# A change to a kernel

A Trainium2 kernel in raw Bass. Each change is traced through the code before it is run; then its result is given, and at the end why.

## The inputs

From the reference program:

~~~python
D_MODEL = 1024
BATCH = 1
SEQ = 512
DEPTH = 1
DEC_BATCH = 8
DEC_SEQ = 1
PAST_LEN = 4096
PAGE_SIZE = 128
N_META = 16
MIX_WIDTH = D_MODEL
SSM_WIDTH = MIX_WIDTH // 2
CONV_WIDTH = MIX_WIDTH - SSM_WIDTH
SSM_GROUP_CH = 16
SSM_GROUPS = SSM_WIDTH // SSM_GROUP_CH
SSM_STATE = 64
CONV_HEADS = 8
CONV_HEAD_DIM = CONV_WIDTH // CONV_HEADS
CONV_K = 3
N_EXPERTS = 32
TOP_K = 4
D_FF = D_MODEL
SWIGLU_LIMIT = 7.0
SWIGLU_ALPHA = 1.702
MOE_BLOCK = 128
EPS = 1e-5
DT_MIN = 1e-3
DT_MAX = 1e-1
kernel_name = "hymba_s5_shortconv_moe_step"
~~~

The reference program's inputs, by name, type and shape:

~~~text
x_prompt: float32 [1, 512, 1024]
x_sample: float32 [8, 1, 1024]
state_ssm_re: float32 [1, 8, 32, 64]
state_ssm_im: float32 [1, 8, 32, 64]
state_conv: float32 [1, 8, 2, 512]
meta_tokens: float32 [16, 1024]
norm_mix: float32 [1, 1024]
w_in: float32 [1, 1024, 2048]
ssm_a_re: float32 [1, 32, 64]
ssm_a_im: float32 [1, 32, 64]
ssm_log_dt: float32 [1, 32]
ssm_b_re: float32 [1, 32, 64, 16]
ssm_b_im: float32 [1, 32, 64, 16]
ssm_c_re: float32 [1, 32, 16, 64]
ssm_c_im: float32 [1, 32, 16, 64]
ssm_d: float32 [1, 512]
w_glu: float32 [1, 512, 512]
b_glu: float32 [1, 512]
conv_w: float32 [1, 3, 512]
norm_out_ssm: float32 [1, 512]
norm_out_conv: float32 [1, 512]
w_out: float32 [1, 1024, 1024]
norm_ffn: float32 [1, 1024]
w_router: float32 [1, 1024, 32]
b_router: float32 [1, 32]
w_gate_up: float32 [1, 32, 1024, 2048]
b_gate_up: float32 [1, 32, 2048]
w_down: float32 [1, 32, 1024, 1024]
b_down: float32 [1, 32, 1024]
norm_final: float32 [1024]
~~~

## The kernel

This version passes the check below. Parts that the changes do not touch are left out, as marked.

~~~python
import math
from contextlib import ExitStack
import concourse.bass as bass
from concourse import mybir
F32 = mybir.dt.float32
F32R = mybir.dt.float32r
BF16 = mybir.dt.bfloat16
I32 = mybir.dt.int32
U32 = mybir.dt.uint32
ALU = mybir.AluOpType
ACT = mybir.ActivationFunctionType
AX_X = mybir.AxisListType.X
P = 128
D = 1024
KD = D // P
NMETA, SEQ, NDEC = 16, 512, 8
NPROMPT = NMETA + SEQ
TOK = NPROMPT + NDEC
NT = (TOK + P - 1) // P
LAST = TOK - (NT - 1) * P
W = 512
MT = W // P
# ... lines 23 to 29 left out
E = 32
TOPK = 4
FF = D
# ... lines 33 to 35 left out
GROUP = 4
NOVER = ((TOK * TOPK + E * (P - 1)) // P - E + GROUP) // GROUP * GROUP
UNITS = 24
LOADS = 8
SLOTS = 6
MISS = 4096.0
HALF = 264
REST = TOK - HALF
def rows(i):
    return P if i < NT - 1 else LAST
# ... lines 46 to 49 left out
    done(nc.vector.tensor_scalar(t, t, -0.5, 1.5, ALU.mult, ALU.add))
    return nc.vector.tensor_tensor(r, r, t, ALU.mult)
def hybrid_step(nc, a, out):
# ... lines 53 to 59 stand in the diff
            return stack.enter_context(nc.sbuf_tensor(name, shape, dt))
        def sem(name):
            return ctx.enter_context(nc.semaphore(name))
        bank = [ctx.enter_context(nc.psum_tensor(f"bank{i}", [P, 512], F32)) for i in range(8)]
        keep = {
            "x": sb(ctx, "x", [P, NT, D]),
            "ident": sb(ctx, "ident", [P, P]),
            "ones": sb(ctx, "ones_col", [P, 1]),
            "conv_ss": sb(ctx, "conv_ss", [P, NT]),
                "ring_lo": sb(ctx, "ring_lo", [P, 16, 1024]),
        }
        with ExitStack() as st:
            mid = {
                "ymix": sb(st, "ymix", [P, MT, TOK]),
                "cmix": sb(st, "cmix", [P, MT, TOK]),
                "w_out": sb(st, "w_out", [P, KD, D]),
            }
            with ExitStack() as s1:
                mixer(nc, a, out, scratch, s1, sb, sem, bank, keep, mid)
            with ExitStack() as s2:
                tables = loop_tables(s2, sb)
                with ExitStack() as s3:
                    router(nc, a, scratch, s3, sb, sem, bank, keep, mid, tables)
                landed = keep["landed"]
                experts(nc, a, scratch, s2, sb, sem, bank, keep, mid, tables, landed)
        with ExitStack() as s4:
            combine(nc, a, out, scratch, s4, sb, sem, keep)
def mixer(nc, a, out, scratch, stack, sb, sem, bank, keep, mid):
    def buf(name, shape, dt=F32):
        return sb(stack, name, shape, dt)
    x, ident = keep["x"], keep["ident"]
    pcol = buf("pcol", [P, 36])
    flat = keep["ring_lo"][:, :, :].rearrange("p a b -> p (a b)")
# ... lines 93 to 110 left out
    hT = buf("hT", [P, KD, TOK])
    hflat = hT[:, :, :].rearrange("p k t -> p (k t)")
    csq = hflat[:, MT * TOK:2 * MT * TOK]
# ... lines 114 to 117 left out
    zg = buf("zg", [P, MT, TOK + 2])
# ... lines 119 to 121 left out
    xs = [xs0[:, 0:D], ublk_flat[:, 0:D]]
    junk = ublk_flat[:, D:2 * D]
# ... lines 124 to 135 left out
    tmp = buf("tmp", [P, 2 * TOK])
# ... lines 137 to 141 left out
    cbl = ublk_flat[0:2 * NDEC, 2 * D:2 * D + W]
    cbt = buf("cbt", [P, MT, 2 * NDEC])
    crow = ct[:, :, :, :].rearrange("p r g h -> p (r g h)")[0:2 + NDEC, :]
    ones = keep["ones"][:, :]
# ... lines 146 to 148 left out
    names = ("ident cleared prow_in prow_psum pcol a_in dt_exp arow a_psum par exps b_in c_in c_psum ct "
             "s0_psum s0_done cb_in cb_psum cbt ss var root rstd xs xT_psum hT proj u_stored u_blk_in apow "
             "p_ready q_ready pt_psum wb k_psum k_sb toep v_psum v "
             "state_in y_psum y_blk yt_psum y_ch st_ready st_psum sttr crow_psum crow "
             "csq gel_in gel_sig y_gelu glu_psum glu_sig out_done cz").split()
    s = {n: sem("m_" + n) for n in names}
    x_in = [sem(f"m_x_in{i}") for i in range(NT)]
    w_in_in = [sem(f"m_w_in{i}") for i in range(4)]
    wglu_in = sem("m_wglu")
    proj_free = [sem("m_proj_free0"), sem("m_proj_free1")]
    dve_step, pool_step = sem("m_dve_step"), sem("m_pool_step")
    keep["wout_in"] = [sem("wout_in0"), sem("wout_in1")]
    keep["x_again"] = sem("x_again")
# ... lines 162 to 165 left out
    block = stack.enter_context(nc.Block())
    @block.sync
    def _(sp):
# ... lines 169 to 185 left out
        sp.dma_start(scratch["u"].rearrange("(m p) t c -> p m (t c)", p=P),
# ... lines 187 to 189 left out
        u_src = scratch["u"].rearrange("(g h) t c -> t h g c", h=GCH)
# ... lines 191 to 200 left out
        for r, (p_out, s_out) in enumerate((("re_p", "re_s"), ("im_p", "im_s"))):
# ... lines 202 to 208 left out
        for b in range(2):
# ... lines 210 to 213 left out
            sp.dma_start(mid["w_out"][:, b * MT:(b + 1) * MT], w_out_src[b]).then_inc(keep["wout_in"][b], 16)
        for i in range(NT - 1):
            load_x(i, keep["x_again"])
        sp.wait_ge(s["out_done"], 7 * 16)
    @block.scalar
    def _(act):
# ... lines 220 to 226 left out
        for i in range(NT):
            n = rows(i)
            act.wait_ge(x_in[i], 32 if i in (0, NT - 1) else 16)
            nc.scalar.activation(junk[0:n], x[0:n, i, :], ACT.Square, accum_out=ss[0:n, i:i + 1]).then_inc(s["ss"], 1)
            act.wait_ge(s["var"], i + 1)
            nc.scalar.activation(ss[0:n, NT + i:NT + i + 1], ss[0:n, i:i + 1], ACT.Sqrt).then_inc(s["root"], 1)
# ... lines 233 to 240 left out
        nc.scalar.activation(sm[:, 1, :], par[:, 2, :], ACT.Exp, scale=float(CH)).then_inc(s["exps"], 1)
        act.wait_ge(s["cleared"], 1)
        for n, m in enumerate(ORDER):
# ... lines 244 to 252 left out
            else:
                dst = zg[:, m - 4, 2:2 + TOK]
                nc.scalar.activation(dst[:, 0:HALF], b0[:, 0:HALF], ACT.Copy)
                nc.scalar.activation(dst[:, HALF:TOK], b1[:, 0:REST], ACT.Copy).then_inc(proj_free[n % 2], 1)
# ... lines 257 to 268 left out
        nc.scalar.activation(csq, mid["cmix"][:, :, :].rearrange("p m t -> p (m t)"), ACT.Square).then_inc(s["csq"], 1)
# ... lines 270 to 288 left out
        act.wait_ge(keep["wout_in"][0], 16)
# ... lines 290 to 297 left out
    def _(pool):
        nc.gpsimd.memset(ident[:], 0.0).then_inc(pool_step, 1)
        pool.wait_ge(pool_step, 1)
        nc.gpsimd.affine_select(out=ident[:], in_=ident[:], compare_op=ALU.not_equal, fill=1.0, base=0,
                                pattern=[[-1, P]], channel_multiplier=1).then_inc(s["ident"], 1)
        for r, n in enumerate(("ssm_b_re", "ssm_b_im")):
            for g2 in range(2):
                pool.dma_start(bt[g2 * NS:(g2 + 1) * NS, r], a[n][0].rearrange("(g a) n h -> a n g h", a=2)[g2]).then_inc(s["b_in"], 16)
        for r, n in enumerate(("ssm_c_re", "ssm_c_im")):
# ... lines 307 to 310 left out
        for r, n in enumerate(("state_ssm_re", "state_ssm_im")):
# ... lines 312 to 323 left out
        steps = pool_step
        n = 1
        for t in range(CH):
            ar = apow[:, 0, t + 1, :].unsqueeze(2).to_broadcast([P, GP, GCH])
            ai = apow[:, 1, t + 1, :].unsqueeze(2).to_broadcast([P, GP, GCH])
# ... lines 329 to 343 left out
    def _(pe):
# ... lines 345 to 347 left out
        def x_transposes(i):
            n = rows(i)
            pe.wait_ge(s["xs"], i + 1)
            if i >= 2:
                pe.wait_ge(s["hT"], 2 * (i - 1))
            for k in range(KD):
                last = nc.tensor.transpose(bank[4 + 2 * (i % 2) + k // 4][:, (k % 4) * P:(k % 4) * P + n],
                                           xs[i % 2][0:n, k * P:(k + 1) * P], ident[0:n, 0:n])
            last.then_inc(s["xT_psum"], 1)
        for i in range(NT):
            x_transposes(i)
# ... lines 359 to 392 left out
        for n, m in enumerate(ORDER):
# ... lines 394 to 396 left out
            for k in range(KD):
                wk = w_in[:, m // 4, k, (m % 4) * P:(m % 4 + 1) * P]
                nc.tensor.matmul(bank[2 * (n % 2)][:, 0:HALF], wk, hT[:, k, 0:HALF], start=(k == 0), stop=(k == KD - 1))
                last = nc.tensor.matmul(bank[2 * (n % 2) + 1][:, 0:REST], wk, hT[:, k, HALF:TOK], start=(k == 0), stop=(k == KD - 1))
# ... lines 401 to 471 left out
        for i in range(NT):
            nc.tensor.matmul(bank[6][0:rows(i), 3 * P + i:3 * P + i + 1], csq[:, i * P:i * P + rows(i)], ones[:, 0:1], start=True, stop=True)
# ... lines 474 to 497 left out
    def _(dve):
        count = [0]
        def done(ins):
            count[0] += 1
            ins.then_inc(dve_step, 1)
            dve.wait_ge(dve_step, count[0])
# ... lines 504 to 520 left out
        nc.vector.memset(ones, 1.0)
        dve.wait_ge(s["pcol"], 1)
        def take_hT(i):
            n = rows(i)
            dve.wait_ge(s["xT_psum"], i + 1)
            for q in range(2):
                tt(hT[:, 4 * q:4 * q + 4, i * P:i * P + n],
                   bank[4 + 2 * (i % 2) + q][:].rearrange("p (k t) -> p k t", k=4)[:, :, 0:n],
                   pcol[:, NM + 4 * q:NM + 4 * q + 4].unsqueeze(2).to_broadcast([P, 4, n]), ALU.mult).then_inc(s["hT"], 1)
        for i in range(NT):
            n = rows(i)
            dve.wait_ge(s["ss"], i + 1)
            ts(ss[0:n, i:i + 1], ss[0:n, i:i + 1], 1.0 / D, ALU.mult, EPS, ALU.add).then_inc(s["var"], 1)
            dve.wait_ge(s["root"], i + 1)
# ... lines 535 to 539 left out
        for j in range(2):
            last = tt(arow[:, 2 + j, :].rearrange("g (a n) -> g a n", a=2), arow[:, j, :].rearrange("g (a n) -> g a n", a=2),
                      dtrow[:].unsqueeze(2).to_broadcast([GP, 2, NS]), ALU.mult)
# ... lines 543 to 550 left out
        c2 = float(math.floor((2 * math.pi - c1) * 2 ** 20) / 2 ** 20)
# ... lines 552 to 587 left out
        for h in (1, 2, 4):
            hi = [apow[:, c, h, :].unsqueeze(1).to_broadcast([P, h, GP]) for c in range(2)]
# ... lines 590 to 597 left out
        while have < NCH:
            n = min(have, NCH - have)
            hi = [rot[:, c, :, have - 1:have].to_broadcast([P, GP, n]) for c in range(2)]
# ... lines 601 to 620 left out
        cmul(bbar[:, 0], bbar[:, 1], cr.unsqueeze(2).to_broadcast([P, GP, GCH]), ci.unsqueeze(2).to_broadcast([P, GP, GCH]),
# ... lines 622 to 639 left out
        done(nc.vector.tensor_copy(rho_v, rho.unsqueeze(2).to_broadcast([P, GP, NCH])))
        nc.vector.memset(rho_v[:, :, 0:1], 0.0).then_inc(s["s0_done"], 1)
        for i in range(CH):
            ar = apow[:, 0, CH - 1 - i, :].unsqueeze(2).to_broadcast([P, GP, GCH])
            ai = apow[:, 1, CH - 1 - i, :].unsqueeze(2).to_broadcast([P, GP, GCH])
# ... lines 645 to 647 left out
        for m in range(MT):
# ... lines 649 to 652 left out
            tt(zg[:, m, 2 + HALF:2 + TOK], zg[:, m, 2 + HALF:2 + TOK], bank[2 * (n % 2) + 1][:, 0:REST], ALU.mult).then_inc(proj_free[n % 2], 1)
# ... lines 654 to 656 left out
            acc, accd = conv[:, 0:NPROMPT], conv[:, NPROMPT:TOK]
            old = cbt[:, m, :].rearrange("p (b k) -> p k b", k=2)
            ts(acc, zg[:, m, 0:NPROMPT], w[0], ALU.mult)
            done(ts(accd, old[:, 0], w[0], ALU.mult))
            stt(acc, zg[:, m, 1:1 + NPROMPT], w[1], acc, ALU.mult, ALU.add)
            done(stt(accd, old[:, 1], w[1], accd, ALU.mult, ALU.add))
            done(stt(conv, zg[:, m, 2:2 + TOK], w[2], conv, ALU.mult, ALU.add))
        def conv_gate_out(m):
# ... lines 665 to 667 left out
            tt(mid["cmix"][:, m, HALF:TOK], mid["cmix"][:, m, HALF:TOK], bank[2 * (n % 2) + 1][:, 0:REST], ALU.mult).then_inc(proj_free[n % 2], 1)
# ... lines 669 to 692 left out
        ab = [apow[:, c, 1, :].unsqueeze(2).to_broadcast([P, GP, NDEC]) for c in range(2)]
# ... lines 694 to 700 left out
        done(tt(csq[:, 0:2 * TOK], csq[:, 0:2 * TOK], csq[:, 2 * TOK:4 * TOK], ALU.add))
        tt(csq[:, 0:TOK], csq[:, 0:TOK], csq[:, TOK:2 * TOK], ALU.add).then_inc(s["csq"], 1)
# ... lines 703 to 708 left out
        nc.vector.tensor_copy(keep["conv_ss"][:, 0:NT - 1], bank[6][:, 3 * P:3 * P + NT - 1])
        nc.vector.tensor_copy(keep["conv_ss"][0:LAST, NT - 1:NT], bank[6][0:LAST, 3 * P + NT - 1:3 * P + NT])
# ... lines 711 to 723 left out
        for m in range(MT):
            dve.wait_ge(s["glu_sig"], 2 * (m + 1))
            tt(mid["ymix"][:, m, 0:NPROMPT].rearrange("p (c t) -> p t c", t=CH), yv[:, m, :, 0:NCH], gel_v(gel)[:, m, :, 0:NCH], ALU.mult)
            tt(mid["ymix"][:, m, NPROMPT:TOK], yv[:, m, 0, DEC0:YC], gel_v(gel)[:, m, 0, DEC0:YC], ALU.mult)
# ... lines 728 to 739 stand in the diff
        src = a["w_gate_up"][0].rearrange("e (p k) n -> e p k n", p=P)[e, :, 2 * j:2 * j + 2, :]
        dst = keep["ring_lo"][:, 4 * j:4 * j + 4, :].rearrange("p (k u) n -> p k (u n)", k=2)
    else:
# ... lines 743 to 746 left out
def router(nc, a, scratch, stack, sb, sem, bank, keep, mid, tb):
    def buf(name, shape, dt=F32):
        return sb(stack, name, shape, dt)
    x, ident = keep["x"], keep["ident"]
    ymix, cmix, w_out = mid["ymix"], mid["cmix"], mid["w_out"]
    sq = buf("sq", [P, MT, TOK])
    gffn = buf("gffn", [P, D])
    hf = buf("hf", [P, 2, D])
# ... lines 755 to 757 left out
    ones = buf("ones", [P, P])
# ... lines 759 to 762 left out
    jk = buf("jk", [P, D], BF16)
    lg = buf("lg", [P, NT, E])
    top = buf("top", [P, NT, 8])
    topi = buf("topi", [P, NT, 8], U32)
    topf = buf("topf", [P, NT, 8])
    iota_i = buf("iota_i", [P, P], I32)
    eqk = buf("eqk", [P, NT, E, TOPK])
    mask = buf("mask", [P, NT, E])
    mask_b = buf("mask_b", [P, NT, E], BF16)
    gate = buf("gate", [P, NT, E])
    gsum = buf("gsum", [P, NT])
    cum = buf("cum", [P, NT, E])
    tokv = buf("tokv", [P, NT])
# ... lines 776 to 783 stand in the diff
    bsrc = (a["b_gate_up"][0], a["b_down"][0])
    bias_src = []
    for h in range(NB):
        lo, hi, split = h * HB, (h + 1) * HB, 2 * FF
        pieces = [(bsrc[0][:, lo:min(hi, split)], 0)] if lo < split else []
        if hi > split:
            pieces.append((bsrc[1][:, max(lo - split, 0):hi - split], max(split - lo, 0)))
        bias_src.append(pieces)
# ... lines 792 to 798 stand in the diff
    TILES = [NT - 1] + list(range(NT - 1))
    block = stack.enter_context(nc.Block())
    @block.sync
    def _(sp):
        sp.dma_start(w_r[:], a["w_router"][0].rearrange("(p k) e -> p k e", p=P)).then_inc(s["wr_in"], 16)
        sp.dma_start(b_r[:], a["b_router"]).then_inc(s["wr_in"], 16)
        sp.dma_start(gffn[:], a["norm_ffn"].to_broadcast([P, D])).then_inc(s["gffn_in"], 16)
        for j in range(4):
            weight_load(sp, a, keep, mid, 0, j).then_inc(keep["landed"][j], 16)
        for q, i in enumerate(TILES):
            if q == NT - 1:
                sp.wait_ge(s["mm"], 2 * NT)
                for j in (4, 5):
# ... lines 812 to 821 stand in the diff
        steps = [0]
        def done(ins):
            steps[0] += 1
            ins.then_inc(s["pool_step"], 1)
            pool.wait_ge(s["pool_step"], steps[0])
        g.iota(iota_i[:], pattern=[[1, P]], base=0, channel_multiplier=0)
        g.iota(tok_i[:], pattern=[[P, NT]], base=0, channel_multiplier=1).then_inc(s["tabs"], 1)
        for h in range(NB):
# ... lines 830 to 834 left out
            if h == 0:
                done(g.memset(tb["pick_row"][:], 0.0))
                for q in range(3):
                    v = tb["pick_row"][q * 32:(q + 1) * 32]
                    done(g.affine_select(out=v, in_=v, compare_op=ALU.not_equal, fill=1.0, base=0,
                                         pattern=[[-1, E]], channel_multiplier=1))
    @block.scalar
    def _(act):
        nc.scalar.activation(sq[:], ymix[:], ACT.Square).then_inc(s["sq"], 1)
        act.wait_ge(s["mix_var"], 1)
        nc.scalar.activation(ssq[:, 0], ssq[:, 2], ACT.Sqrt).then_inc(s["mix_root"], 1)
        for q, i in enumerate(TILES):
            n = rows(i)
            act.wait_ge(s["x_new"], 2 * (q + 1))
            nc.scalar.activation(jk[0:n], x[0:n, i, :], ACT.Square, accum_out=ss2[0:n, 2, i:i + 1]).then_inc(s["xsq"], 1)
# ... lines 850 to 856 left out
        act.wait_ge(s["sub"], NT)
        nc.scalar.activation(gate[:], gate[:], ACT.Exp).then_inc(s["exp"], 1)
    @block.tensor
    def _(pe):
        def ssm_sums():
            pe.wait_ge(s["sq"], 2)
            for i in range(NT):
                last = nc.tensor.matmul(bank[7][0:rows(i), i:i + 1], sq[:, 0, i * P:i * P + rows(i)], keep["ones"][:, 0:1], start=True, stop=True)
            last.then_inc(s["sums"], 1)
        def route(q):
            i, n = TILES[q], rows(TILES[q])
# ... lines 868 to 878 left out
            nc.tensor.matmul(o, ones[0:1, 0:n], b_r[:], start=False, stop=True).then_inc(s["logits"], 1)
        for b in range(2):
            pe.wait_ge(keep["wout_in"][b], 16)
        for q, i in enumerate(TILES):
            n = rows(i)
            for h in range(2):
                if q >= 1:
                    pe.wait_ge(mm_free[h], q)
                for c, src in enumerate((ymix, cmix)):
# ... lines 888 to 899 left out
        pe.wait_ge(s["mask"], NT)
        pe.wait_ge(s["rows"], 1)
# ... lines 902 to 907 left out
        last.then_inc(s["rank_psum"], 1)
    @block.vector
    def _(dve):
        v = nc.vector
        steps = [0]
        def done(ins):
            steps[0] += 1
            ins.then_inc(s["step"], 1)
            dve.wait_ge(s["step"], steps[0])
        def bias_parts(h):
            dve.wait_ge(s["bias_in"], 48 * sum(bias_pieces[0:h + 1]))
            out_b = tb["bias"][:, h * HB:(h + 1) * HB]
# ... lines 920 to 926 left out
        v.memset(ones[:], 1.0)
# ... lines 928 to 931 left out
        dve.wait_ge(s["sq"], 1)
        done(v.tensor_tensor(sq[:, 0:2, :], sq[:, 0:2, :], sq[:, 2:4, :], ALU.add))
        v.tensor_tensor(sq[:, 0, :], sq[:, 0, :], sq[:, 1, :], ALU.add).then_inc(s["sq"], 1)
        dve.wait_ge(s["sums"], 1)
        for i in range(NT):
            n = rows(i)
            v.tensor_scalar(ssq[0:n, 2, 2 * i:2 * i + 1], bank[7][0:n, i:i + 1], 1.0 / W, EPS, ALU.mult, ALU.add)
            last = v.tensor_scalar(ssq[0:n, 2, 2 * i + 1:2 * i + 2], keep["conv_ss"][0:n, i:i + 1], 1.0 / W, EPS, ALU.mult, ALU.add)
        last.then_inc(s["mix_var"], 1)
        dve.wait_ge(s["mix_root"], 1)
        refine_rsqrt(nc, done, ssq[:, 0], ssq[:, 1], ssq[:, 2]).then_inc(s["rows"], 1)
        dve.wait_ge(s["rows"], 1)
        dve.wait_ge(s["tabs"], 1)
        v.tensor_copy(tb["iota_s"][:], iota_i[:])
        done(v.tensor_copy(tokv[:], tok_i[:]))
        v.tensor_scalar(valid[:], tokv[:], float(TOK), None, ALU.is_lt)
        v.tensor_scalar(tri[:], tb["iota_s"][:], tokv[:, 0:1], None, ALU.is_gt)
        rank, slotval = tb["rank"], tb["slotval"]
        v.memset(rank[:], -1.0)
# ... lines 951 to 959 stand in the diff
            dve.wait_ge(s["logits"], q + 1)
            done(v.tensor_copy(lg[0:n, i, :], bank[6 + q % 2][0:n, 0:E]))
            done(v.max(out=top[:, i, :], in_=lg[:, i, :]))
            done(v.max_index(out=topi[:, i, :], in_max=top[:, i, :], in_values=lg[:, i, :]))
            v.tensor_tensor(gate[:, i, :], lg[:, i, :], top[:, i, 0:1].to_broadcast([P, E]), ALU.subtract).then_inc(s["sub"], 1)
            done(v.tensor_copy(topf[:, i, :], topi[:, i, :]))
            done(v.tensor_tensor(eqk[:, i], iota_e.unsqueeze(2).to_broadcast([P, E, TOPK]),
                                 topf[:, i, 0:TOPK].unsqueeze(1).to_broadcast([P, E, TOPK]), ALU.is_equal))
# ... lines 968 to 974 stand in the diff
            n = rows(i)
            for h in range(2):
                dve.wait_ge(s["mm"], 2 * q + h + 1)
# ... lines 978 to 983 left out
            v.tensor_scalar(ss2[0:n, 2, i:i + 1], ss2[0:n, 2, i:i + 1], 1.0 / D, EPS, ALU.mult, ALU.add).then_inc(s["x_var"], 1)
# ... lines 985 to 991 left out
                                   op0=ALU.mult, op1=ALU.mult).then_inc(s["hf"], 1)
            if q < NB:
                bias_parts(q)
# ... lines 995 to 1001 stand in the diff
        done(v.tensor_scalar(gsum[:], gsum[:], 1e-30, None, ALU.max))
# ... lines 1003 to 1009 stand in the diff
        dve.wait_ge(s["rank_psum"], 1)
        done(v.tensor_scalar(cum[:], bank[7][:, 0:NT * E].rearrange("p (i e) -> p i e", i=NT), 1.0, None, ALU.add))
        done(v.tensor_tensor(cum[:], cum[:], mask[:], ALU.mult))
        v.tensor_scalar(rank[:], cum[:], -1.0, None, ALU.add)
        c, extra, upto = cnt[:, 0, :], cnt[:, 1, :], cnt[:, 2, :]
        done(v.tensor_copy(c, bank[7][:, NT * E:(NT + 1) * E]))
        done(v.tensor_scalar(extra, c, float(P), None, ALU.is_gt))
# ... lines 1017 to 1032 stand in the diff
        return sb(stack, name, shape, dt)
    ident = keep["ident"]
    ring_lo, ring_hi = keep["ring_lo"], mid["w_out"]
    w_hi = buf("w_hi", [P, SLOTS, 1024], F32R)
    w_lo = buf("w_lo", [P, SLOTS, 1024], F32R)
# ... lines 1038 to 1040 left out
    h_lo = buf("h_lo", [P, KD, P], F32R)
    yflat = mid["ymix"][:, :, :].rearrange("p m t -> p (m t)")
    cflat = mid["cmix"][:, :, :].rearrange("p m t -> p (m t)")
# ... lines 1044 to 1051 stand in the diff
    s = {n: sem("e_" + n) for n in (
        "w_hi w_lo w_used onehot sel_psum sel idx x_in xT_psum x_hi x_lo gu_psum gu_read g_min sig h hT_psum h_hi h_lo "
        "y_psum y_sb y_stored y_out y_free curd turns".split())}
    block = stack.enter_context(nc.Block())
    gu = ring_lo[:, :, :].rearrange("p (k u) (f n) -> p k u f n", k=KD, f=2)
# ... lines 1057 to 1060 left out
    def high(j):
        return w_hi[:, j % SLOTS, :].rearrange("p (u n) -> p u n", u=2)
    def low(j):
        return w_lo[:, j % SLOTS, :].rearrange("p (u n) -> p u n", u=2)
    def overflow(eng, work):
        with eng.Fori(0, NOVER // GROUP) as g:
            some = eng.value_load(tb["over_i"][0:1, 1, bass.ds(g * GROUP, 1)], min_val=0, max_val=1)
            with eng.If(some > 0):
                with eng.Fori(0, GROUP) as i:
                    b = g * GROUP + i
                    active = eng.value_load(tb["over_i"][0:1, 1, bass.ds(b, 1)], min_val=0, max_val=1)
                    with eng.If(active > 0):
                        work(b)
    def over_expert(eng, b):
        return eng.value_load(tb["over_i"][0:1, 0, bass.ds(b, 1)], min_val=0, max_val=E - 1)
    @block.sync
    def _(sp):
        def load(e, q):
            for j in range(LOADS):
                sp.wait_ge(s["w_lo"], UNITS * q + (8 + 2 * j + 2 - UNITS))
                weight_load(sp, a, keep, mid, e, j).then_inc(landed[j], 16)
        with sp.Fori(1, E) as e:
            load(e, e)
        overflow(sp, lambda b: load(over_expert(sp, b), b + E))
    @block.gpsimd
    def _(pool):
# ... lines 1087 to 1089 left out
        def gather(q):
            pool.wait_ge(s["idx"], q + 1)
            pool.sem_inc(s["turns"], 1)
            nc.gpsimd.indirect_dma_start(xg, None, scratch["hf"], bass.IndirectOffsetOnAxis(ap=idx_next[:, 0:1].bitcast(U32), axis=0),
                                         bounds_check=TOK - 1, oob_is_err=False).then_inc(s["x_in"], 16)
# ... lines 1095 to 1112 stand in the diff
        def split(q, j, first=False):
            if j % 2 == 0 and (j < 8 or j >= 16):
                act.wait_ge(landed[j // 2 if j < 8 else j // 2 - 4], 16 * q + 16)
            if not first:
                act.wait_ge(s["w_used"], UNITS * q + (j + 1 - SLOTS))
            nc.scalar.activation(high(j), raw(j), ACT.Copy).then_inc(s["w_hi"], 1)
        def take_x(q):
            act.wait_ge(s["xT_psum"], q + 1)
            for h in range(2):
                nc.scalar.activation(x_hi[:, 4 * h:4 * h + 4, :].rearrange("p k t -> p (k t)"), bank[h][:], ACT.Copy).then_inc(s["x_hi"], 1)
        def gated(q, half):
            act.wait_ge(s["g_min"], 2 * q + half + 1)
            nc.scalar.activation(g_sb, g_sb, ACT.Gelu_apprx_sigmoid).then_inc(s["sig"], 1)
# ... lines 1126 to 1132 stand in the diff
                elif j == 17:
                    take_h(q, 0)
                elif j == 20:
                    gated(q, 1)
# ... lines 1137 to 1146 stand in the diff
            act.wait_ge(s["curd"], q + 1)
            for h in range(2):
                last = nc.scalar.activation(yo[:, h * 512:(h + 1) * 512], bank[4 + h][:], ACT.Copy, scale=gate_cur[:, 0:1])
            last.then_inc(s["y_sb"], 1)
# ... lines 1151 to 1157 stand in the diff
        act.sem_inc(s["y_free"], 1)
        nc.scalar.preload_act_table(ACT.Gelu_apprx_sigmoid)
        for j in range(SLOTS):
            split(0, j, first=True)
        take_x(0)
        with act.Fori(0, E - 1) as e:
            body(e, True)
        body(E - 1, False)
        overflow(act, over)
    @block.tensor
    def _(pe):
# ... lines 1169 to 1175 stand in the diff
            pe.wait_ge(s["x_in"], 16 * q + 16)
            for k in range(KD):
                last = nc.tensor.transpose(bank[k // 4][:, (k % 4) * P:(k % 4 + 1) * P], xg[:, k * P:(k + 1) * P], ident[:])
            last.then_inc(s["xT_psum"], 1)
# ... lines 1180 to 1184 left out
        def products(q, j):
            v_hi, v_lo, k, b = (x_hi, x_lo, j % 8, 2 * (j // 8)) if j < 16 else (h_hi, h_lo, j - 16, 4)
            pe.wait_ge(s["w_lo"], UNITS * q + (j + 1))
            for first, (v, part) in ((True, (v_hi, high)), (False, (v_hi, low)), (False, (v_lo, high))):
                for u in range(2):
                    last = nc.tensor.matmul(bank[b + u][:], v[:, k, :], part(j)[:, u, :], start=(k == 0 and first), stop=False)
            last.then_inc(s["w_used"], 1)
        def add_bias(e, b, cols, done):
            for u in range(2):
# ... lines 1194 to 1219 stand in the diff
                    half = j // 8
# ... lines 1221 to 1235 stand in the diff
        v = nc.vector
        def pick(e, base):
            v.scalar_tensor_tensor(out=onehot, in0=tb["rank"][:, :, bass.ds(e, 1)].to_broadcast([P, NT, P]), scalar=base,
                                   in1=tb["iota_s"][:].unsqueeze(1).to_broadcast([P, NT, P]),
# ... lines 1240 to 1253 stand in the diff
            v.tensor_tensor(low(j), raw(j), high(j).bitcast(F32), ALU.subtract).then_inc(s["w_lo"], 1)
        def take_x(q):
            for h in range(2):
                dve.wait_ge(s["x_hi"], 2 * q + h + 1)
                c = slice(4 * h, 4 * h + 4)
                last = v.tensor_tensor(x_lo[:, c, :].rearrange("p k t -> p (k t)"), bank[h][:],
                                       x_hi[:, c, :].rearrange("p k t -> p (k t)").bitcast(F32), ALU.subtract)
            last.then_inc(s["x_lo"], 1)
# ... lines 1262 to 1266 left out
        def swiglu(q, half):
            dve.wait_ge(s["gu_psum"], 2 * q + half + 1)
            g, u = g_sb, u_sb
            v.tensor_scalar(g, bank[2 * half][:], LIMIT, None, ALU.min).then_inc(s["g_min"], 1)
            v.tensor_scalar(u, bank[2 * half + 1][:], LIMIT, -LIMIT, ALU.min, ALU.max).then_inc(s["gu_read"], 1)
# ... lines 1272 to 1286 stand in the diff
                    swiglu(q, 1)
# ... lines 1288 to 1305 stand in the diff
        take_slots(0)
        for j in range(SLOTS):
# ... lines 1308 to 1337 stand in the diff
            sp.wait_ge(fin, q + 1)
            if i == 0:
                sp.dma_start(y_p[0:P - NMETA, :], of[NMETA:P, 0, :]).then_inc(stored, 16)
            elif i < NT - 1:
                sp.dma_start(y_p[i * P - NMETA:(i + 1) * P - NMETA, :], of[:, i, :]).then_inc(stored, 16)
            else:
                n = LAST - NDEC
                sp.dma_start(y_p[SEQ - n:SEQ, :], of[0:n, i, :]).then_inc(stored, 16)
                sp.dma_start(out["y_s"][:, 0, :], of[n:LAST, i, :]).then_inc(stored, 16)
# ... lines 1347 to 1356 stand in the diff
    def _(dve):
        v = nc.vector
        count = [0]
        def done(ins):
            count[0] += 1
            ins.then_inc(step, 1)
            dve.wait_ge(step, count[0])
        def variance(q):
            i, n = TILES[q], rows(TILES[q])
            dve.wait_ge(sq, q + 1)
            v.tensor_scalar(ssf[0:n, 2, i:i + 1], ssf[0:n, 2, i:i + 1], 1.0 / D, EPS, ALU.mult, ALU.add).then_inc(var, 1)
        def inverse(q):
            i, n = TILES[q], rows(TILES[q])
            dve.wait_ge(root, q + 1)
            done(refine_rsqrt(nc, done, ssf[0:n, 0, i:i + 1], ssf[0:n, 1, i:i + 1], ssf[0:n, 2, i:i + 1]))
        def output(q):
# ... lines 1373 to 1396 stand in the diff
        "b_gate_up", "w_down", "b_down", "norm_final"]
_OUTS = [("y_p", (1, SEQ, D)), ("y_s", (NDEC, 1, D)), ("re_p", (1, 1, GROUPS, NS)), ("im_p", (1, 1, GROUPS, NS)),
         ("conv_p", (1, 1, 2, W)), ("re_s", (1, NDEC, GROUPS, NS)), ("im_s", (1, NDEC, GROUPS, NS)), ("conv_s", (1, NDEC, 2, W))]
def kernel(**inputs):
# ... lines 1401 to 1405 left out
    for name in _INS:
        v = np.ascontiguousarray(inputs[name])
        arrays[f"in_{name}"] = v
        a[name] = nc.dram_tensor(f"in_{name}", v.shape, mybir.dt.from_np(v.dtype), kind="ExternalInput").ap()
    out = {n: nc.dram_tensor(f"out_{n}", shape, F32, kind="ExternalOutput").ap() for n, shape in _OUTS}
# ... lines 1411 to 1413 left out
~~~

## The check

Each version is built for the chip and then run in the instruction-level simulator with its race detector on. The run must end, and the outputs must be finite and agree with the reference within bounds. A version can fail by a data race, a semaphore race, a deadlock, NaN or inf, wrong values, a read of memory that it has not written, or a refusal by the build. The simulator fills memory that was never written with NaN and refuses most reads of bytes that still belong to an earlier tile.

## Change 1, to the kernel above

~~~diff
--- before.py
+++ after.py
@@ -53,7 +53,7 @@
     scratch = {
         "u": nc.dram_tensor("u_shuffle", [W, CH, YC], F32).ap(),
         "hf": nc.dram_tensor("ffn_in", [TOK, D], F32).ap(),
-        "picked": nc.dram_tensor("expert_rows", [TOK * TOPK, D], F32).ap(),
+        "acc": nc.dram_tensor("token_sums", [TOK + P, D], F32).ap(),
     }
     with ExitStack() as ctx:
         def sb(stack, name, shape, dt=F32):
@@ -728,12 +728,13 @@
 def loop_tables(stack, sb):
     return {
         "rank": sb(stack, "rank", [P, NT, E]),
-        "slotval": sb(stack, "slotval", [P, NT, E, 3, 3], BF16),
+        "slotval": sb(stack, "slotval", [P, NT, E, 2, 3], BF16),
         "iota_s": sb(stack, "iota_s", [P, P]),
         "pick_row": sb(stack, "pick_row", [96, E], BF16),
         "bias": sb(stack, "bias", [96, 3 * FF], BF16),
-        "over_i": sb(stack, "over_i", [P, 2, NOVER], I32),
-        "over_base": sb(stack, "over_base", [P, NOVER]),
+        "over_i": sb(stack, "over_i", [P, 2, NOVER + 1], I32),
+        "over_base": sb(stack, "over_base", [P, NOVER + 1]),
+        "spare": sb(stack, "spare", [P, 1]),
     }
 def weight_load(eng, a, keep, mid, e, j):
     if j < 4:
@@ -776,8 +777,8 @@
     tok_i = buf("tok_i", [P, NT], I32)
     valid = buf("valid", [P, NT])
     cnt = buf("cnt", [P, 4, E])
-    om = buf("om", [P, 2, NOVER, E])
-    of = buf("of", [P, 4, NOVER])
+    om = buf("om", [P, 2, NOVER + 1, E])
+    of = buf("of", [P, 4, NOVER + 1])
     NB = 4
     HB = 3 * FF // NB
     bf = buf("bf", [96, HB])
@@ -792,7 +793,7 @@
     bias_pieces = [len(p) for p in bias_src]
     s = {n: sem("r_" + n) for n in (
         "bias_done consts gffn_in wr_in bias_in sq sums rows mix_var mix_root mm x_new xsq x_var x_root hf hfT_psum hfT logits "
-        "sub exp mask rank_psum step pool_step done tabs".split())}
+        "sub exp mask rank_psum acc_set step pool_step done tabs".split())}
     hf_stored = [sem("r_hf_stored0"), sem("r_hf_stored1")]
     mm_free = [sem("r_mm_free0"), sem("r_mm_free1")]
     keep["landed"] = [sem(f"landed{j}") for j in range(LOADS)]
@@ -812,10 +813,14 @@
                     weight_load(sp, a, keep, mid, 0, j).then_inc(keep["landed"][j], 16)
             sp.wait_ge(s["hf"], q + 1)
             sp.dma_start(scratch["hf"][i * P:i * P + rows(i), :], hf[0:rows(i), q % 2, :]).then_inc(hf_stored[q % 2], 16)
+            sp.dma_start(scratch["acc"][i * P:i * P + rows(i), :], x[0:rows(i), i, :]).then_inc(s["acc_set"], 16)
+            if i == 0:
+                sp.dma_start(scratch["acc"][TOK:TOK + P, :], x[:, 0, :]).then_inc(s["acc_set"], 16)
         for j in (6, 7):
             weight_load(sp, a, keep, mid, 0, j).then_inc(keep["landed"][j], 16)
         for c in range(2):
             sp.wait_ge(hf_stored[c], 16 * len(range(c, NT, 2)))
+        sp.wait_ge(s["acc_set"], 16 * (NT + 1))
     @block.gpsimd
     def _(pool):
         g = nc.gpsimd
@@ -951,9 +956,8 @@
         done(v.memset(slotval[:], 0.0))
         for i in range(NT):
             v.memset(slotval[:, i, :, 0, 0], i * P - MISS)
-            v.memset(slotval[:, i, :, 1, 0], TOPK * (i * P - MISS))
-        v.tensor_copy(slotval[:, :, :, 0, 1], tokv[:, 0:1].unsqueeze(2).to_broadcast([P, NT, E]))
-        done(v.tensor_scalar(slotval[:, :, :, 1, 1], tokv[:, 0:1].unsqueeze(2).to_broadcast([P, NT, E]), float(TOPK), None, ALU.mult))
+        v.tensor_scalar(tb["spare"][:], tokv[:, 0:1], float(TOK), None, ALU.add)
+        done(v.tensor_copy(slotval[:, :, :, 0, 1], tokv[:, 0:1].unsqueeze(2).to_broadcast([P, NT, E])))
         iota_e = tb["iota_s"][:, 0:E]
         def pick_experts(q):
             i, n = TILES[q], rows(TILES[q])
@@ -968,7 +972,6 @@
             done(v.tensor_reduce(mask[:, i, :], eqk[:, i], AX_X, ALU.add))
             done(v.tensor_scalar(mask[:, i, :], mask[:, i, :], valid[:, i:i + 1], None, ALU.mult))
             v.tensor_copy(mask_b[:, i, :], mask[:, i, :]).then_inc(s["mask"], 1)
-            done(v.tensor_tensor_scan(cum[:, i, :], ones[:, 0:E], mask[:, i, :], 0.0, ALU.mult, ALU.add))
         dve.wait_ge(s["gffn_in"], 16)
         dve.wait_ge(keep["x_again"], 16 * NT)
         for q, i in enumerate(TILES):
@@ -995,7 +998,6 @@
             if q >= 1:
                 pick_experts(q - 1)
         pick_experts(NT - 1)
-        v.tensor_scalar(slotval[:, :, :, 1, 2], cum[:], -1.0, None, ALU.add)
         dve.wait_ge(s["exp"], 1)
         done(v.tensor_tensor(gate[:], gate[:], mask[:], ALU.mult))
         done(v.tensor_reduce(gsum[:], gate[:], AX_X, ALU.add))
@@ -1003,7 +1005,7 @@
         done(v.reciprocal(gsum[:], gsum[:]))
         done(v.tensor_tensor(gate[:], gate[:], gsum[:].unsqueeze(2).to_broadcast([P, NT, E]), ALU.mult))
         for c in range(3):
-            part = slotval[:, :, :, 2, c]
+            part = slotval[:, :, :, 1, c]
             done(v.tensor_copy(part, gate[:]))
             if c < 2:
                 done(v.tensor_tensor(gate[:], gate[:], part, ALU.subtract))
@@ -1017,16 +1019,16 @@
         for t in range(2, NT):
             done(v.scalar_tensor_tensor(out=extra, in0=c, scalar=float(t * P), in1=extra, op0=ALU.is_gt, op1=ALU.add))
         done(v.tensor_tensor_scan(upto, ones[:, 0:E], extra, 0.0, ALU.mult, ALU.add))
-        b_no = tb["iota_s"][:, 0:NOVER]
-        done(v.tensor_tensor(om[:, 0], upto.unsqueeze(1).to_broadcast([P, NOVER, E]),
-                             b_no.unsqueeze(2).to_broadcast([P, NOVER, E]), ALU.is_le))
+        b_no = tb["iota_s"][:, 0:NOVER + 1]
+        done(v.tensor_tensor(om[:, 0], upto.unsqueeze(1).to_broadcast([P, NOVER + 1, E]),
+                             b_no.unsqueeze(2).to_broadcast([P, NOVER + 1, E]), ALU.is_le))
         v.tensor_reduce(of[:, 0, :], om[:, 0], AX_X, ALU.add)
-        done(v.tensor_tensor(om[:, 1], om[:, 0], extra.unsqueeze(1).to_broadcast([P, NOVER, E]), ALU.mult))
+        done(v.tensor_tensor(om[:, 1], om[:, 0], extra.unsqueeze(1).to_broadcast([P, NOVER + 1, E]), ALU.mult))
         done(v.tensor_reduce(of[:, 1, :], om[:, 1], AX_X, ALU.add))
         done(v.tensor_tensor(of[:, 2, :], b_no, of[:, 1, :], ALU.subtract))
         v.tensor_scalar(tb["over_base"][:], of[:, 2, :], 1.0, float(P), ALU.add, ALU.mult)
         v.tensor_scalar(tb["over_i"][:, 0, :], of[:, 0, :], float(E - 1), None, ALU.min)
-        v.tensor_tensor(tb["over_i"][:, 1, :], upto[:, E - 1:E].to_broadcast([P, NOVER]), b_no, ALU.is_gt).then_inc(s["done"], 1)
+        v.tensor_tensor(tb["over_i"][:, 1, :], upto[:, E - 1:E].to_broadcast([P, NOVER + 1]), b_no, ALU.is_gt).then_inc(s["done"], 1)
         dve.wait_ge(s["done"], 1)
 def experts(nc, a, scratch, stack, sb, sem, bank, keep, mid, tb, landed):
     def buf(name, shape, dt=F32):
@@ -1044,8 +1046,8 @@
     xg, yo = yflat[:, 0:D], yflat[:, D:2 * D]
     g_sb, u_sb, h_sb = (cflat[:, c * 512:(c + 1) * 512] for c in range(3))
     onehot = cflat[:, 1536:1536 + NT * P // 2].bitcast(BF16).rearrange("p (i s) -> p i s", i=NT)
-    idx_next = buf("idx_next", [P, 2], I32)
-    sel = buf("sel", [P, 3])
+    idx_next = buf("idx_next", [P, 1], I32)
+    sel = buf("sel", [P, 2])
     row_cur = buf("row_cur", [P, 1], I32)
     gate_cur = buf("gate_cur", [P, 1])
     zero = buf("zero", [P, 1])
@@ -1095,18 +1097,17 @@
         def scatter(q):
             pool.wait_ge(s["y_sb"], q + 1)
             pool.sem_inc(s["turns"], 1)
-            nc.gpsimd.indirect_dma_start(scratch["picked"], bass.IndirectOffsetOnAxis(ap=row_cur[:, 0:1].bitcast(U32), axis=0), yo, None,
-                                         bounds_check=TOK * TOPK - 1, oob_is_err=False).then_inc(s["y_stored"], 16)
+            nc.gpsimd.indirect_dma_start(scratch["acc"], bass.IndirectOffsetOnAxis(ap=row_cur[:, 0:1].bitcast(U32), axis=0), yo, None,
+                                         bounds_check=TOK + P - 1, oob_is_err=True, compute_op=ALU.add).then_inc(s["y_stored"], 16)
             pool.wait_ge(s["y_stored"], 16 * q + 16)
             pool.sem_inc(s["y_out"], 1)
         def over(b):
-            gather(b + E)
+            gather(b + E + 1)
             scatter(b + E)
         gather(0)
-        with pool.Fori(0, E - 1) as e:
+        with pool.Fori(0, E) as e:
             gather(e + 1)
             scatter(e)
-        scatter(E - 1)
         overflow(pool, over)
     @block.scalar
     def _(act):
@@ -1126,7 +1127,7 @@
         def take_h(q, half):
             act.wait_ge(s["hT_psum"], 2 * q + half + 1)
             nc.scalar.activation(h_hi[:, 4 * half:4 * half + 4, :].rearrange("p k t -> p (k t)"), bank[6 + half][:], ACT.Copy).then_inc(s["h_hi"], 1)
-        def body(q, nxt):
+        def body(q, ahead):
             for j in range(SLOTS, UNITS):
                 if j == 13:
                     gated(q, 0)
@@ -1137,10 +1138,11 @@
                 elif j == 22:
                     take_h(q, 1)
                 split(q, j)
-            if nxt:
-                for j in range(SLOTS):
-                    if j == 1:
-                        take_x(q + 1)
+            if ahead:
+                split(q + 1, 0)
+            take_x(q + 1)
+            if ahead:
+                for j in range(1, SLOTS):
                     split(q + 1, j)
             act.wait_ge(s["y_psum"], q + 1)
             act.wait_ge(s["y_out"], q + 1)
@@ -1151,7 +1153,6 @@
             act.wait_ge(s["y_sb"], q + 1)
             act.sem_inc(s["y_free"], 1)
         def over(b):
-            take_x(b + E)
             for j in range(SLOTS):
                 split(b + E, j)
             body(b + E, False)
@@ -1169,7 +1170,7 @@
         def select(e, q):
             pe.wait_ge(s["onehot"], q + 1)
             for i in range(NT):
-                last = nc.tensor.matmul(bank[7][:, 0:9], onehot[:, i, :], tb["slotval"][:, i, bass.ds(e, 1), :, :].rearrange("p a b c -> p (a b c)"),
+                last = nc.tensor.matmul(bank[7][:, 0:6], onehot[:, i, :], tb["slotval"][:, i, bass.ds(e, 1), :, :].rearrange("p a b c -> p (a b c)"),
                                         start=(i == 0), stop=(i == NT - 1))
             last.then_inc(s["sel_psum"], 1)
         def x_transposes(q):
@@ -1194,26 +1195,24 @@
                 last = nc.tensor.matmul(bank[b + u][:], tb["pick_row"][:, bass.ds(e, 1)].to_broadcast([96, P]),
                                         tb["bias"][:, cols[u]:cols[u] + 512], start=False, stop=True)
             last.then_inc(done, 1)
-        def body(q, e, nxt):
+        def body(q, e, e_next):
             pe.wait_ge(s["x_lo"], q + 1)
             for j in range(UNITS):
                 if j in (0, 8):
                     pe.wait_ge(s["gu_read"], 2 * q + j // 8 + 1)
-                if j == 8 and nxt:
-                    select(e + 1, q + 1)
+                if j == 8:
+                    select(e_next, q + 1)
                 if j == 12:
                     h_transposes(q, 0)
                 if j == 16:
                     pe.wait_ge(s["h_lo"], 2 * q + 1)
                     pe.wait_ge(s["y_free"], q + 1)
                 if j == 18:
-                    if nxt:
-                        pe.wait_ge(s["idx"], q + 2)
+                    pe.wait_ge(s["idx"], q + 2)
                     h_transposes(q, 1)
                 if j == 20:
-                    if nxt:
-                        pe.wait_ge(s["gu_read"], 2 * q + 3)
-                        x_transposes(q + 1)
+                    pe.wait_ge(s["gu_read"], 2 * q + 3)
+                    x_transposes(q + 1)
                     pe.wait_ge(s["h_lo"], 2 * q + 2)
                 products(q, j)
                 if j in (7, 15):
@@ -1221,15 +1220,12 @@
                     add_bias(e, 2 * half, (half * 512, FF + half * 512), s["gu_psum"])
             add_bias(e, 4, (2 * FF, 2 * FF + 512), s["y_psum"])
         def over(b):
-            e = over_expert(pe, b)
-            select(e, b + E)
-            x_transposes(b + E)
-            body(b + E, e, False)
+            body(b + E, over_expert(pe, b), over_expert(pe, b + 1))
         select(0, 0)
         x_transposes(0)
         with pe.Fori(0, E - 1) as e:
-            body(e, e, True)
-        body(E - 1, E - 1, False)
+            body(e, e, e + 1)
+        body(E - 1, E - 1, over_expert(pe, 0))
         overflow(pe, over)
     @block.vector
     def _(dve):
@@ -1240,14 +1236,13 @@
                                    op0=ALU.subtract, op1=ALU.is_equal).then_inc(s["onehot"], 1)
         def take_slots(q):
             dve.wait_ge(s["sel_psum"], q + 1)
-            v.tensor_reduce(sel[:], bank[7][:, 0:9].rearrange("p (a c) -> p a c", a=3), AX_X, ALU.add).then_inc(s["sel"], 1)
+            v.tensor_reduce(sel[:], bank[7][:, 0:6].rearrange("p (a c) -> p a c", a=2), AX_X, ALU.add).then_inc(s["sel"], 1)
             dve.wait_ge(s["sel"], q + 1)
-            v.tensor_scalar(idx_next[:, 0:1], sel[:, 0:1], MISS, None, ALU.add)
-            v.tensor_scalar(idx_next[:, 1:2], sel[:, 1:2], TOPK * MISS, None, ALU.add).then_inc(s["idx"], 1)
+            v.tensor_scalar(idx_next[:], sel[:, 0:1], MISS, tb["spare"][:, 0:1], ALU.add, ALU.min).then_inc(s["idx"], 1)
         def keep_slots(q):
             dve.wait_ge(s["y_out"], q + 1)
-            v.tensor_copy(row_cur[:], idx_next[:, 1:2])
-            v.tensor_copy(gate_cur[:], sel[:, 2:3]).then_inc(s["curd"], 1)
+            v.tensor_copy(row_cur[:], idx_next[:])
+            v.tensor_copy(gate_cur[:], sel[:, 1:2]).then_inc(s["curd"], 1)
             dve.wait_ge(s["curd"], q + 1)
         def split(q, j):
             dve.wait_ge(s["w_hi"], UNITS * q + (j + 1))
@@ -1272,15 +1267,13 @@
             dve.wait_ge(s["gu_read"], 2 * q + half + 3)
             dve.wait_ge(s["sig"], 2 * q + half + 1)
             v.scalar_tensor_tensor(out=h_sb, in0=u, scalar=1.0, in1=g, op0=ALU.add, op1=ALU.mult).then_inc(s["h"], 1)
-        def body(q, e, nxt):
-            if nxt:
-                pick(e + 1, zero[:, 0:1])
+        def body(q, e_next, base, ahead):
+            pick(e_next, base)
             for j in range(SLOTS, UNITS):
                 if j == 13:
                     swiglu(q, 0)
                     keep_slots(q)
-                    if nxt:
-                        take_slots(q + 1)
+                    take_slots(q + 1)
                 elif j == 17:
                     take_h(q, 0)
                 elif j == 20:
@@ -1288,18 +1281,16 @@
                 elif j == 22:
                     take_h(q, 1)
                 split(q, j)
-            if nxt:
-                for j in range(SLOTS):
-                    if j == 1:
-                        take_x(q + 1)
+            if ahead:
+                split(q + 1, 0)
+            take_x(q + 1)
+            if ahead:
+                for j in range(1, SLOTS):
                     split(q + 1, j)
         def over(b):
-            pick(over_expert(dve, b), tb["over_base"][:, bass.ds(b, 1)])
-            take_slots(b + E)
-            take_x(b + E)
             for j in range(SLOTS):
                 split(b + E, j)
-            body(b + E, 0, False)
+            body(b + E, over_expert(dve, b + 1), tb["over_base"][:, bass.ds(b + 1, 1)], False)
         v.memset(zero[:], 0.0).then_inc(s["gu_read"], 2)
         dve.wait_ge(s["gu_read"], 2)
         pick(0, zero[:, 0:1])
@@ -1308,30 +1299,25 @@
             split(0, j)
         take_x(0)
         with dve.Fori(0, E - 1) as e:
-            body(e, e, True)
-        body(E - 1, E - 1, False)
+            body(e, e + 1, zero[:, 0:1], True)
+        body(E - 1, over_expert(dve, 0), tb["over_base"][:, 0:1], False)
         overflow(dve, over)
 def combine(nc, a, out, scratch, stack, sb, sem, keep):
     x = keep["x"]
-    ring = keep["ring_lo"][:, :, :].rearrange("p (b k) n -> p b k n", k=TOPK)
-    NB = 4
     gfin = sb(stack, "gfin", [P, D])
     ssf = sb(stack, "ssf", [P, 3, NT])
-    jf = sb(stack, "jf", [P, D])
+    jf = sb(stack, "jf", [P, 2, D])
     of = sb(stack, "of_fin", [P, NT, D])
-    g_in, summed, sq, var, root, fin, stored, step = (sem("c_" + n) for n in "g_in summed sq var root fin stored step".split())
-    rows_in = [sem(f"c_rows{i}") for i in range(NB)]
+    g_in, sq, var, root, fin, stored, step = (sem("c_" + n) for n in "g_in sq var root fin stored step".split())
+    rows_in = [sem(f"c_rows{i}") for i in range(NT)]
     block = stack.enter_context(nc.Block())
-    picked = scratch["picked"].rearrange("(t k) n -> t k n", k=TOPK)
     outs = 1 + (NT - 2) + 2
     TILES = [NT - 1] + list(range(NT - 1))
     @block.sync
     def _(sp):
         for q, i in enumerate(TILES):
-            if q >= NB:
-                sp.wait_ge(summed, q - NB + 1)
-            sp.dma_start(ring[0:rows(i), q % NB], picked[i * P:i * P + rows(i)]).then_inc(rows_in[q % NB], 16)
-            if q == 0:
+            sp.dma_start(x[0:rows(i), i, :], scratch["acc"][i * P:i * P + rows(i)]).then_inc(rows_in[i], 16)
+            if q == 1:
                 sp.dma_start(gfin[:], a["norm_final"].unsqueeze(0).to_broadcast([P, D])).then_inc(g_in, 16)
         y_p = out["y_p"][0]
         for q, i in enumerate(TILES):
@@ -1347,10 +1333,17 @@
         sp.wait_ge(stored, 16 * outs)
     @block.scalar
     def _(act):
+        def square(q):
+            i, n = TILES[q], rows(TILES[q])
+            act.wait_ge(rows_in[i], 16)
+            if q >= 2:
+                act.wait_ge(sq, q - 1)
+            nc.scalar.activation(jf[0:n, q % 2], x[0:n, i, :], ACT.Square, accum_out=ssf[0:n, 2, i:i + 1]).then_inc(sq, 1)
+        square(0)
         for q, i in enumerate(TILES):
             n = rows(i)
-            act.wait_ge(summed, q + 1)
-            nc.scalar.activation(jf[0:n], x[0:n, i, :], ACT.Square, accum_out=ssf[0:n, 2, i:i + 1]).then_inc(sq, 1)
+            if q + 1 < NT:
+                square(q + 1)
             act.wait_ge(var, q + 1)
             nc.scalar.activation(ssf[0:n, 0, i:i + 1], ssf[0:n, 2, i:i + 1], ACT.Sqrt).then_inc(root, 1)
     @block.vector
@@ -1373,24 +1366,14 @@
             i, n = TILES[q], rows(TILES[q])
             v.scalar_tensor_tensor(out=of[0:n, i, :], in0=x[0:n, i, :], scalar=ssf[0:n, 0, i:i + 1], in1=gfin[0:n, :],
                                    op0=ALU.mult, op1=ALU.mult).then_inc(fin, 1)
-        for q, i in enumerate(TILES):
-            n = rows(i)
-            dve.wait_ge(rows_in[q % NB], 16 * (q // NB + 1))
-            r = ring[0:n, q % NB]
-            v.tensor_tensor(r[:, 0], r[:, 0], r[:, 1], ALU.add)
-            if q >= 1:
-                variance(q - 1)
-            done(v.tensor_tensor(r[:, 2], r[:, 2], r[:, 3], ALU.add))
-            done(v.tensor_tensor(r[:, 0], r[:, 0], r[:, 2], ALU.add))
-            v.tensor_tensor(x[0:n, i, :], x[0:n, i, :], r[:, 0], ALU.add).then_inc(summed, 1)
+        variance(0)
+        for q in range(NT):
+            if q + 1 < NT:
+                variance(q + 1)
+            inverse(q)
             if q == 0:
                 dve.wait_ge(g_in, 16)
-            else:
-                inverse(q - 1)
-                output(q - 1)
-        variance(NT - 1)
-        inverse(NT - 1)
-        output(NT - 1)
+            output(q)
 _INS = ["x_prompt", "x_sample", "state_ssm_re", "state_ssm_im", "state_conv", "meta_tokens", "norm_mix", "w_in",
         "ssm_a_re", "ssm_a_im", "ssm_log_dt", "ssm_b_re", "ssm_b_im", "ssm_c_re", "ssm_c_im", "ssm_d", "w_glu", "b_glu",
         "conv_w", "norm_out_ssm", "norm_out_conv", "w_out", "norm_ffn", "w_router", "b_router", "w_gate_up",
~~~

### Trace

1. Hunks in order.
- Scratch: DRAM `acc` [664, D] replaces `picked`.
- `loop_tables`: `slotval` pairs 3 to 2, `over_i` and `over_base` one column longer, new `spare` [P,1].
- Router buffers: `om`, `of` get NOVER+1 columns.
- Router semaphores: `acc_set` added.
- Router sync: stores of `x` to `acc`, one final wait.
- Router vector: slot row value gone, `spare` made, `cum` scan dropped, gate parts moved to pair 1, overflow tables widened.
- Experts: `idx_next` and `sel` narrower; the scatter adds into `acc`; every body now selects, gathers, transposes and takes x for q+1.
- Combine: `ring`, `summed` removed; `x` reloaded from `acc`; `jf` doubled; `rows_in` per tile.

2. Constants: TOK = 536, NT = 5, LAST = 24. NOVER is (2144+4064)//128 = 48, then (48-32+4)//4*4 = 20. Router space: `om` +256 B, `of` +16 B, `slotval` 2880 to 1920 B, so it shrinks. Combine gains 4 KiB of `jf` after the large `mid` buffers are released. Space closes.

3. Are all bytes of `acc` written before an add reads them? TILES = [4,0,1,2,3]. Tile 4 stores rows 512..535, tiles 0..3 rows 0..511, and `if i == 0:` stores 536..663 from all 128 partitions of `x[:, 0, :]`. Six DMAs make 96, and `sp.wait_ge(s["acc_set"], 16 * (NT + 1))` waits for 96, the full total, so sharing one semaphore cannot let it pass early. The stores stand behind `sp.wait_ge(s["hf"], q + 1)`; the op that increments `hf` follows the updates of x for that tile on the vector engine. Lines 985 to 991 are left out, but no printed line of the router writes x after it.

4. Can an accumulate repeat a destination row? The Trainium skill's DMA page warns that duplicates inside one indirect accumulate lose addends. A used slot gives (i*128 - 4096) + p + 4096, a token, and one expert has a token once. An unused slot gives 0 + 4096, and `MISS, tb["spare"][:, 0:1], ALU.add, ALU.min` cuts it to 536 + p, different in every partition. A real row is at most 535, below 536 + p, so min keeps it. The largest is 663, equal to the bound with `oob_is_err=True`. -4096 to -3584 in steps of 128 and 0..127 are exact in BF16. Third part of pair 0 stays zero from the memset. No duplicate.

5. Two scatters for one token come from different experts. Does the later read-modify-write overlap the earlier? `pool.wait_ge(s["y_stored"], 16 * q + 16)` stands after each scatter, so all 16 increments land before the next issue. The accumulate is issued from gpsimd, the software path the skill requires for it. Ordered.

6. Gather with the new indices: `bounds_check=TOK - 1, oob_is_err=False`; 536 + p is beyond 535, so unused slots are still skipped. Their gate is 0, so yo adds 0 to spare rows provided xg is finite. The initialisation of xg would be in lines 1087 to 1089, left out, and the skipping itself is unchanged.

7. Pool counts. Before the loop gather(0); trips e = 0..31 do gather(e+1), scatter(e): gathers 0..32, scatters 0..31. Overflow b=0: gather(33), scatter(32). For gather(32), idx must reach 33: DVE in body(31) runs take_slots(32), waiting sel_psum 33, from PE `select(e_next, q + 1)` at j = 8, waiting onehot 33 from the `pick` that opens DVE body(31). Counts agree: initial pick, then one per body.

8. Middle trip q = 10. DVE j = 13: swiglu(10,0) waits gu_psum 21, given after PE product 7; keep_slots waits y_out 11, take_slots waits sel_psum 12. PE has passed j = 8 by then: its wait for gu_read 22 needs only the initial 2 plus the 20 of earlier bodies. PE at 18 waits idx 12 before bank 7 gets h half 1, so the bank's select result has been read. PE at 20 waits gu_read 23, meaning banks 0 and 1 are read, then x_in 192 for x_transposes(11). Pool issues gather(11) before scatter(10), so no cycle.

9. Bank 7 at the next select: its reader is take_h(q,1); PE waits `h_lo` 2q+2 at j = 20, before body q+1 begins. xg: select(q+1) is after x_transposes(q) on PE, whose matmuls complete in order, so idx q+2 implies the old xg was read. idx_next: take_slots(q+1) rewrites it after gu_psum, itself after x_in of q. keep_slots copies it to row_cur first, and waits curd. row_cur is guarded by y_out; gate_cur likewise, since y_out follows y_sb.

10. Last fixed trip, q = 31, ahead False. ACT: split units 6..23, take_x(32), then yo. DVE: same units, take_x(32). xT_psum 33 comes at PE j = 20 needing w_lo up to unit 19, which both engines produce beforehand. ACT unit 23 needs w_used 24*31+18, product 17. No circle. x_hi is overwritten only after xT_psum 33, after product 15 read it.

11. Overflow, b = 0, q = 32: ACT and DVE both split 0..5 then body; take_x(32) was done, and PE waits x_lo 33. x_lo has one increment per take_x, so 33 arrives. Active blocks are contiguous from 0, because the flag is total > b, so q has no gaps.

12. Index b+1 reaches 20; the tables have 21 columns. For the first inactive b the table gives expert 31, base 128: a real second block may be picked and gathered, but no scatter follows it, so nothing is added twice. With no match every index is out of bounds; whether such a gather still posts 16 is something the Trainium skill does not say, though a completed DMA's semaphore counts engines rather than rows. The risk is small.

13. Router removal: the dropped scan fed only the dropped row slot; `cum[:]` is later wholly written from bank 7 before use. The mask product keeps its `done`, so later readers of mask are ordered. `spare` reads tokv after its `done`, and a later `done` follows it.

14. Combine. ACT: square(0), square(1), wait var 1, sqrt 0, square(2) (waits sq 1, freeing jf half 0), wait var 2. DVE: variance(0), variance(1), inverse(0), output(0), variance(2) needs sq 3, which needs only var 1 before it. Last: q = 4 has no further square; var 5 comes before inverse(3). output reads x through root, behind square's `rows_in[i]` 16. The reload follows the experts block, whose pool stream ends on y_stored. gfin is loaded at q = 1 once, and g_in 16 is awaited.

15. Semaphores: combine has 7 + 5 against 8 + 4 before, the router one more.

16. Nothing found stands as a fault. The riskiest new access is the indirect add into `acc`; distinct spare rows through `ALU.min` and the `y_stored` wait close it. The remaining doubt is the prefetch past the last block. The forecast is a pass.

Verdict before the run: it passes the check (chance of passing: 86 in 100).

### Result

The version passed the check. It also gave the right result on a Trainium2 chip.

## Why change 1 passed

A near version failed with a data race:

~~~text
RaceCondition: Single-core race (core 0)
WRITE(jf) without proper synchronization with prior op WRITE(jf) which is Activation instruction #1179, but this WRITE is only synchronized with Activation instructions through #1178.
Prior Instruction I-4677 : ACT Activation wait:S[c_rows4]>=16 out=[dt.float32@jf_set:[[1024, 24], [1, 1024]], dt.float32@ssf_set+14:[[15, 24], [1, 1]]] in=[dt.float32@x_set+4096:[[5120, 24], [1, 1024]], 0, 1, 0] func=ActivationFunctionType.Square  update:S[c_sq]++1
[cut]
~~~

From that version to this one:

~~~diff
--- before.py
+++ after.py
@@ -1307,5 +1307,5 @@
     gfin = sb(stack, "gfin", [P, D])
     ssf = sb(stack, "ssf", [P, 3, NT])
-    jf = sb(stack, "jf", [P, D])
+    jf = sb(stack, "jf", [P, 2, D])
     of = sb(stack, "of_fin", [P, NT, D])
     g_in, sq, var, root, fin, stored, step = (sem("c_" + n) for n in "g_in sq var root fin stored step".split())
@@ -1337,5 +1337,7 @@
             i, n = TILES[q], rows(TILES[q])
             act.wait_ge(rows_in[i], 16)
-            nc.scalar.activation(jf[0:n], x[0:n, i, :], ACT.Square, accum_out=ssf[0:n, 2, i:i + 1]).then_inc(sq, 1)
+            if q >= 2:
+                act.wait_ge(sq, q - 1)
+            nc.scalar.activation(jf[0:n, q % 2], x[0:n, i, :], ACT.Square, accum_out=ssf[0:n, 2, i:i + 1]).then_inc(sq, 1)
         square(0)
         for q, i in enumerate(TILES):
~~~

The easiest break lies in the new schedule of `combine`. The kernel before the change ran one Square per turn: after `.then_inc(sq, 1)` came `act.wait_ge(var, q + 1)`, and `variance(q)` raises `var` only after `dve.wait_ge(sq, q + 1)`. So every Square had finished before the next one wrote `jf`.

The change issues `square(0)` and `square(1)` with no such wait between them. The near version kept `jf` as `[P, D]`, and its run reports two unordered writes of `jf`. I-4677 is the first: it waits on `c_rows4`, has 24 partitions and reads `x_set+4096`, which is tile 4, `TILES[0]`. The printed part of the message does not name the second write. It must be `square(1)`: every later Square stands behind `act.wait_ge(var, q + 1)` at q = 0, and `variance(0)` raises `var` only after `square(0)` has completed.

Here the two halves of `jf` separate them: `jf = sb(stack, "jf", [P, 2, D])` with `jf[0:n, q % 2]`. `square(2)` returns to half 0 behind `act.wait_ge(sq, q - 1)`, that is `sq` at 1, so `square(0)` is complete. The rule comes from the message: issue order on ScalarE does not order two writes of the same bytes. A completion wait or an explicit drain must.

Elsewhere, `ALU.min` with `spare` gives unused slots distinct rows, and the `y_stored` wait keeps two accumulates apart, as the Trainium skill's DMA page requires.

The trace in hindsight. The forecast was right. Step 14 traced the place that broke the near version: it noted `square(2) (waits sq 1, freeing jf half 0)`, which is the order that reuse of a half needs, but it did not say that `square(0)` and `square(1)`, the pair that raced there, write different halves. Step 16 ranked the indirect add as riskier. Steps 4 and 5 closed that add with distinct rows 536 + p and a full wait per scatter.

Step 6 rested on left-out lines for the first contents of xg, and step 3 on left-out lines for the last write of x. Step 12 left open a gather whose rows are all out of bounds. The pass, in the simulator and on the chip, settles these for the test's inputs; whether such an all-skipped gather occurred is not shown.

To carry over. When a change issues one ScalarE activation ahead of the wait that used to separate it from the previous one, check every output both write, discarded ones included: each needs its own bytes, or a completion wait or an explicit drain before reuse.
